# A change to a kernel

A Trainium2 kernel in Tile. Each change is traced through the code before it is run; then its result is given, and at the end why.

## The inputs

From the reference program:

~~~python
D_MODEL = 1024
BATCH = 1
SEQ = 256
DEPTH = 1
GRID_W = 64
CTX_LEN = 256
HEAD_DIM = 64
NA_HEADS = 8
NA_WIN_R = 8
NA_WIN_C = 16
GQA_HEADS = 8
GQA_KV_HEADS = 2
Q_BLOCK = 128
ROPE_THETA = 10000.0
N_EXPERTS = 32
TOP_K = 4
D_FF = D_MODEL
SWIGLU_LIMIT = 7.0
SWIGLU_ALPHA = 1.702
EXPERT_BLOCK = 128
NORM_EPS = 1e-6
NA_WIDTH = NA_HEADS * HEAD_DIM
GQA_WIDTH = GQA_HEADS * HEAD_DIM
GQA_KV_WIDTH = GQA_KV_HEADS * HEAD_DIM
IN_SPLITS = (NA_WIDTH, NA_WIDTH, GQA_KV_WIDTH, GQA_KV_WIDTH, NA_WIDTH, GQA_WIDTH, D_MODEL, D_MODEL)
KV_COLS = 2 * NA_WIDTH + 2 * GQA_KV_WIDTH
IN_COLS = sum(IN_SPLITS)
CHUNK = 64
GLA_HEADS = 4
GLA_DK = 64
GLA_DV = 128
GLA_LOWRANK = 16
GLA_TAU = 16.0
FOX_HEADS = 8
FOX_HD = 64
D_FF_2 = 2816
CONV_W = 3
EPS = 1e-6
GLA_WIDTH = GLA_HEADS * GLA_DV
FOX_WIDTH = FOX_HEADS * FOX_HD
IN_COLS_2 = sum(IN_SPLITS_2)
IN_OFFSETS = tuple(int(v) for v in np.cumsum(IN_SPLITS_2)[:-1])
_drawn_inputs = setup_inputs
def setup_inputs(seed=0):
    out = dict(first_inputs(seed))
    for name, value in second_inputs(seed + 1).items():
        if name != "x":
            out[name + "_2"] = value
    return out
def setup_inputs(seed=0):
    import zlib
    import numpy as np
    out = dict(_drawn_inputs(seed))
    spreads = {}
    factors = {'g_post_ffn': 2.977,
     'rpb': 3.609,
     'g_qnorm': 4.543,
     'g_knorm': 4.834,
     'b_router': 2.822,
     'b_gu': 6.633,
     'b_dn': 8.0,
     'norm_mix_g_2': 3.873,
     'gla_alpha_b_2': 3.783,
     'gla_out_norm_g_2': 8.0,
     'fox_q_norm_g_2': 8.0,
     'fox_k_norm_g_2': 8.0,
     'gate_b_2': 3.987,
     'norm_ffn_g_2': 12.512,
     'conv_b_2': 17.303,
     'norm_final_g_2': 7.811}
    for name, (base, spread) in spreads.items():
        noise = np.random.default_rng([zlib.crc32(name.encode()), seed]).standard_normal(out[name].shape)
        drawn = base * np.exp(spread * noise) if base else spread * noise
        out[name] = __import__('jax').numpy.asarray(drawn.astype(out[name].dtype))
    for name, factor in factors.items():
        out[name] = (out[name] * factor).astype(out[name].dtype)
    return out
~~~

## The kernel

This version passes the check below. Parts that the changes do not touch are left out, as marked.

~~~python
import math
from contextlib import ExitStack
from itertools import chain
import concourse.bass as bass
import concourse.tile as tile
from concourse import mybir
from concourse.masks import make_identity
from concourse._compat import with_exitstack
F32 = mybir.dt.float32
F32R = mybir.dt.float32r
BF16 = mybir.dt.bfloat16
I32 = mybir.dt.int32
# ... lines 13 to 20 left out
D = 1024
KD = D // P
T = 256
NT = T // P
# ... lines 25 to 62 left out
        for key in keys:
# ... lines 64 to 73 left out
        whole = math.prod(shape[1:]) * mybir.dt.size(dtype) % LINE == 0
        pool = self.large if self.at.setdefault(tag or name, whole) else self.small
        return pool.tile(shape, dtype, tag=tag or name, name=name, **more)
class Halves:
    def __init__(self, pool, dtype, tags, name):
        self.tiles = [pool.tile([P, KD // 2, T], dtype, tag=tags[n], name=f"{name}{n}") for n in range(2)]
    def __getitem__(self, at):
        p, k, t = at
        if isinstance(k, slice):
            return self.tiles[2 * k.start // KD][p, :, t]
        return self.tiles[2 * k // KD][p, k % (KD // 2), t]
def run(steps):
    for _ in steps:
        pass
def weave(main, steps, side, n):
    done = 0
    for u, _ in enumerate(main):
        while done * steps < n * (u + 1) and u < steps:
            next(side, None)
            done += 1
@with_exitstack
def kernel_body(ctx: ExitStack, tc: tile.TileContext, i: dict, out: bass.AP, dbg=None, upto=99, n_experts=NE):
    nc = tc.nc
    ctx.enter_context(tc.manual_schedule())
    def show(name, ap):
        if dbg is not None and name in dbg:
            nc.gpsimd.dma_start(out=dbg[name], in_=ap)
    const = Lined(ctx, tc, name="const", bufs=1, fill=96)
    whi = Lined(ctx, tc, name="whi", bufs=2)
    wring = Lined(ctx, tc, name="wring", bufs=RING, fill=64)
    dpool = ctx.enter_context(tc.tile_pool(name="dpool", bufs=1, space=DRAM))
    ring = Ring(nc)
    w_mod = i["w_mod"][0]
    w_in = i["w_in"][0]
    wmr = w_mod.rearrange("(p k) c -> k p c", k=KD)
    def add_mod(g, ks=range(KD)):
        for k in ks:
            ring.add(("mod", g, k), [P, 2048], wmr[k, :, g * 2048 : (g + 1) * 2048])
    def add_cols(key, w, c0, cols, first=0):
        wv = w.rearrange("(k p) c -> p k c", p=P)
        for g in range(first, cols // 256):
            ring.add((key, g), [P, KD, 256], wv[:, :, c0 + g * 256 : c0 + (g + 1) * 256])
    def add_out(key, w, g):
        ring.add((key, g), [P, 4, 512], w.rearrange("(k p) c -> p k c", p=P)[:, :, g * 512 : (g + 1) * 512])
    wm0 = w_mod.rearrange("(p k) c -> p k c", k=KD)
    for c in range(2):
        for n in range(4):
            c0 = n % 2 * D + c * 512
            ring.add(("mod", c, n, 0), [P, 4, 512], wm0[:, n // 2 * 4 : n // 2 * 4 + 4, c0 : c0 + 512])
        if c == 0:
            wv = w_in.rearrange("(k p) c -> p k c", p=P)
            ring.add(("qa", 0), [P, KD, 256], wv[:, :, 1280:1536])
    add_cols("qa", w_in, 1280, 512, 1)
    for key, c0, cols in ( ("ka", 0, 512), ("va", 512, 512), ("kvb", 1024, 256), ("qb", 1792, 512)):
        add_cols(key, w_in, c0, cols)
    wg = w_in.rearrange("(k p) c -> p k c", p=P)
    for g in range(4):
        ring.add(("ga", g), [P, KD, 256], wg[:, :, 2304 + g * 256 : 2560 + g * 256])
        add_mod(1, range(2 * g, min(2 * g + 2, 7)))
    for g in range(4):
        ring.add(("gb", g), [P, KD, 256], wg[:, :, 3328 + g * 256 : 3584 + g * 256])
        add_mod(*((1, (7,)), (2, (0, 1)), (2, (2, 3)), (2, (4,)))[g])
    for g in range(2):
        add_out("woa", i["w_out_a"][0], g)
        add_mod(2, ((5, 6), (7,))[g])
    for g in range(2):
        add_out("wob", i["w_out_b"][0], g)
    add_cols("wo", i["w_o"][0], 0, D)
    for e in range(n_experts):
        for k in range(KD):
            ring.add(("gu", e, k), [P, 2048], i["w_gu"][0, e, k * P : (k + 1) * P, :])
        for k in range(4):
            ring.add(("dn", e, k), [P, 2, D], i["w_dn"][0, e, 2 * k * P : (2 * k + 2) * P, :].rearrange("(k p) c -> p k c", p=P))
    n_moe = len(ring.plan)
    w_in2 = i["w_in_2"][0]
    for key, c0, cols in (("fq", 1552, 512), ("fk", 2064, 512), ("fv", 2576, 512), ("gv", 512, 512), ("gqk", 0, 512), ("gr", 1024, 512),
                          ("gg", 3096, 1024), ("gf", 4120, 1024)):
        add_cols(key, w_in2, c0, cols)
    for key in ("w_fox_branch_2", "w_gla_branch_2"):
        for g in range(2):
            add_out(key, i[key][0], g)
    add_cols("wo2", i["w_out_2"][0], 0, D)
    wup = i["w_up_2"][0].rearrange("(k p) c -> p k c", p=P)
    wdn = i["w_down_2"][0].rearrange("(k p) c -> p k c", p=P)
    NG = DFF2 // 256
    for g in range(NG + 1):
        for n, key in enumerate(("ua", "uv")):
            if g < NG:
                ring.add((key, g), [P, KD, 256], wup[:, :, n * DFF2 + g * 256 : n * DFF2 + (g + 1) * 256])
        if g:
            ring.add(("wd", g - 1), [P, 2, D], wdn[:, 2 * g - 2 : 2 * g, :])
    x_sb = const.tile([P, NT, D], F32, tag="x_sb", name="x_sb")
    ident = const.tile([P, P], F32, name="ident")
    mhalf = const.tile([P, 16], F32, name="mhalf")
    nc.vector.memset(mhalf, -0.5)
    w_tok = const.tile([P, NT, NE], F32, name="w_tok")
    place = const.tile([P, NT, NE], F32, tag="place", name="place")
    counts = const.tile([P, NE], I32, name="counts")
    iota_f = const.tile([P, T], F32, name="iota_f")
    pick = const.tile([32 * 3, NE], BF16, name="pick")
    colT = const.tile([P, P], F32, name="colT")
    moe = ExitStack()
    mid = Lined(moe, tc, name="mid", bufs=1)
    short = ExitStack()
    early = Lined(short, tc, name="early", bufs=1)
    wide = ExitStack()
    pw_ = Lined(wide, tc, name="wide", bufs=1, fill=32, side="right")
# ... lines 181 to 217 left out
    h_f = [pool.tile([P, KD, T], F32, tag=tag, name=f"h_f{tag}") for pool, tag in ((early, "qp"), (mid, "va"))]
    def squares(n):
        junk = early.tile([P, D], F32, tag="bias", name=f"junk{n}")
        nc.scalar.activation(out=junk, in_=(x_sb, ctx_sb)[n // 2][:, n % 2, :], func=AF.Square, accum_out=sums[:, n : n + 1])
# ... lines 222 to 275 left out
    bias_t = early.tile([P, 8, 6, 64], F32, tag="bias", name="bias_t")
# ... lines 277 to 297 left out
    def position_bias():
        bias_r = [pp.tile([P, 24, 64], F32, tag=tag, name=f"bias_r{tag}") for tag in ("qb", "kvqb")]
# ... lines 300 to 310 left out
    def expert_biases():
# ... lines 312 to 314 left out
        for r in range(3):
# ... lines 316 to 318 left out
            if r < 2:
                nc.vector.tensor_tensor(out=bf[:, 0:768], in0=bf[:, 0:768], in1=sl[:, 0:768], op=ALU.subtract)
            nc.gpsimd.dma_start(out=bgu_dr[32 * r : 32 * r + 32, :].rearrange("e (q c) -> (e q) c", q=4), in_=sl[:, 0:512])
            nc.gpsimd.dma_start(out=bdn_dr[32 * r : 32 * r + 32, :].rearrange("e (q c) -> (e q) c", q=4), in_=sl[:, 512:768])
    dense_keys = [key for key, _, _ in ring.plan if key[0] not in ("mod", "gu", "dn")]
    splits, ahead_of = {}, [0, 0]
    def split_steps(lows):
        n, end = ahead_of
        if n == end or dense_keys[n] not in ring.tiles:
            return
        key = dense_keys[n]
# ... lines 330 to 334 left out
        for q in range(4):
            wq, hq, lq = (a[:, 512 * q : 512 * q + 512] for a in flat)
            nc.scalar.copy(hq, wq)
            def low(eng=nc.vector, q=q, wq=wq, hq=hq, lq=lq):
                eng.tensor_tensor(out=lq, in0=wq, in1=hq.bitcast(F32), op=ALU.subtract)
                if q == 3:
                    ring.done(key)
            if lows is None:
                low()
            else:
                lows.append(low)
            if q == 3:
                splits[key] = (hi, lo)
                ahead_of[0] += 1
            yield q == 3
    under_way, in_use = [], []
    def split_next(steps=4, lows=None):
        for _ in range(steps):
            if ahead_of[0] >= ahead_of[1]:
                return
            if not under_way:
                if len(splits) + len(in_use) > 1:
                    return
                under_way.append(split_steps(lows))
            if next(under_way[0], True):
                under_way.clear()
    def load_split(key, steps=4):
        while key not in splits:
            split_next(1)
        hi, lo = splits.pop(key)
        in_use[:] = [key]
        split_next(steps)
        def at(k, c0, c1):
            return hi[:, k, c0:c1], lo[:, k, c0:c1]
        return at
    later = []
    def run_later():
        todo = later[:]
        later.clear()
        for f in todo:
            f()
    def mm3(ps, a, b, first, last):
        (ah, al), (bh, bl) = a, b
        nc.tensor.matmul(ps, ah, bh, start=first, stop=False)
        nc.tensor.matmul(ps, ah, bl, start=False, stop=False)
        nc.tensor.matmul(ps, al, bh, start=False, stop=last)
    def dense_T(key, cols, acts, emit, spread=False, first=0):
        for g in range(first, cols // 256):
            w = load_split((key, g), 2 if spread else 4)
            for b in range(2):
                ps = ps_a.tile([P, 512], F32, tag="a", name=f"ps_{key}_{g}_{b}")
                for n, (hi, lo) in enumerate(acts):
                    for k in range(KD):
                        mm3(ps[:, n * T : (n + 1) * T], w(k, b * P, (b + 1) * P), (hi[:, k, :], lo[:, k, :]), k == 0, k == KD - 1)
                        if spread and k == KD // 2 - 1:
                            split_next(1)
                            yield
                emit(2 * g + b, ps[:, : len(acts) * T])
                split_next(1 if spread else 2)
                yield
    def dense_tok(key, cols, acts, emit, order=None, spread=False):
        w = {}
        for g, t in order or [(g, t) for g in range(cols // 256) for t in range(NT * len(acts))]:
# ... lines 398 to 405 left out
            split_next(2)
            run_later()
            yield
    ahead_of[1] = dense_keys.index(("fq", 0))
# ... lines 410 to 429 left out
    def modulated_low(r, k, eng):
        hi, lo = (h[:, k, :] for h in h_hl[r])
        eng.tensor_tensor(out=lo, in0=h_f[r][:, k, :], in1=hi.bitcast(F32), op=ALU.subtract)
# ... lines 433 to 450 left out
    run(first_products(0))
# ... lines 452 to 466 left out
    def attention(name, q_of, kT, v_of, tiles, bias, out_of):
# ... lines 468 to 479 left out
        def likely(u, ps):
# ... lines 481 to 483 left out
            if bias is not None:
                bias(h, t, ps)
            nc.vector.tensor_reduce(out=mx[:, 0:1], in_=ps[:, :n], axis=AX.X, op=ALU.max, negate=True)
            pr = pp.tile([P, 512], F32, tag="pr", name=f"p_{name}{u}", bufs=3)
            nc.scalar.activation(out=pr[:, :n], in_=ps[:, :n], func=AF.Exp, bias=mx[:, 0:1], accum_out=mx[:, 1:2])
# ... lines 489 to 508 left out
        def values(j):
            po = ps_a.tile([P, 512], F32, tag="a", name=f"o_{name}{j}")
            for kt in range(tiles(NT - 1)):
                c0 = min(t for t in range(NT) if tiles(t) > kt) * P
                for e in range(2):
                    nc.tensor.matmul(po[64 * e : 64 * e + 64, c0:T], v_of(2 * j + e, kt), pts[2 * j + e][:, kt, c0:],
                                     start=(kt == 0), stop=(kt == tiles(NT - 1) - 1))
            del pts[2 * j], pts[2 * j + 1]
            o_hi, o_lo = out_of()
            nc.scalar.copy(o_hi[:, j, :], po[:, 0:T])
            nc.vector.tensor_tensor(out=o_lo[:, j, :], in0=po[:, 0:T], in1=o_hi[:, j, :].bitcast(F32), op=ALU.subtract)
# ... lines 520 to 536 left out
    v_a = mid.tile([P, 4, 512], F32, tag="va", name="v_a")
# ... lines 538 to 554 left out
    next(beside)
    for b in first_products(1):
        if b == 0:
            split_next()
        emit_q(b, ps_q[b][:, :T])
    for n, _ in enumerate(dense_T("qa", 512, [h_x], emit_q, first=1)):
# ... lines 561 to 563 left out
    for n, _ in enumerate(dense_T("ka", 512, [h_x, h_c], lambda cb, ps: nc.scalar.copy(kT_a[:, cb, :], ps))):
        for _ in range(2 if n else 0):
            next(beside, None)
    v_steps = dense_tok("va", 512, [h_x, h_c], lambda t, c, ps: nc.scalar.copy(v_a[:, t, c], ps))
    for _ in range(6):
        next(v_steps)
        next(beside, None)
    run(beside)
    kvqb = pp.tile([P, 2, 4, 256], F32, tag="kvqb", name="kvqb")
    kvb = kvqb[:, 0]
    qb = kvqb[:, 1].rearrange("p (t a) c -> p t (a c)", t=NT)
# ... lines 575 to 585 left out
    nc.gpsimd.tensor_tensor(out=w24l, in0=w24, in1=w24h.bitcast(F32), op=ALU.subtract)
    q_b = pp.tile([P, 4, T], F32, tag="qb", name="q_b")
# ... lines 588 to 618 left out
    def positions():
        for t in range(4):
            src = kvb[:, t, 0:P].rearrange("p (h d) -> p h d", d=HD)
# ... lines 622 to 637 left out
        for t in range(NT):
            qn = roped(qb[:, t, :].rearrange("p (h d) -> p h d", d=HD), 8, t, 0, f"q{t}",
# ... lines 640 to 649 left out
    def mod_rows():
        mrows = mid.tile([P, 4, 512], F32, tag="va", name="mrows")
# ... lines 652 to 657 left out
    def mods():
# ... lines 659 to 672 left out
        for g in (1, 2):
# ... lines 674 to 685 left out
            else:
                finish(2, row)
                ring.widen(mid, "va", 1, n_moe)
            yield
    mod_steps = mods()
    def side_a():
        yield from v_steps
        yield from dense_tok("kvb", 256, [h_x, h_c], lambda t, c, ps: nc.scalar.copy(kvb[:, t, c], ps))
        turns = positions()
        for _ in dense_tok("qb", 512, [h_x], lambda t, c, ps: nc.scalar.copy(qb[:, t, c], ps)):
            next(turns)
            yield
        for n, _ in enumerate(dense_T("ga", D, [h_x], gate(tga))):
            next(turns, None)
            if n < 7:
                next(mod_steps)
            yield
        run(turns)
# ... lines 704 to 709 left out
    run(side)
# ... lines 711 to 716 left out
    def merge(key, o, gate, then, spread=False):
        for g in range(2):
            w = load_split((key, g), 2 if spread else 4)
            for c2 in range(2):
                for b in range(2):
# ... lines 722 to 729 left out
                    split_next(1)
                    yield
    def both(ga, gb, yh, yl):
        def then(c):
            nc.vector.tensor_tensor(out=gb[:, c, :], in0=gb[:, c, :], in1=ga[:, c, :], op=ALU.add)
            nc.scalar.copy(yh[:, c, :], gb[:, c, :])
            nc.gpsimd.tensor_tensor(out=yl[:, c, :], in0=gb[:, c, :], in1=yh[:, c, :].bitcast(F32), op=ALU.subtract)
        return then
    def side_b():
        next(mod_steps)
# ... lines 740 to 742 left out
        for gen in (dense_T("gb", D, [h_x], gate(tgb), spread=True), merge("woa", o_of(0), tga, None, spread=True)):
            for n, _ in enumerate(gen):
                if n % 2:
                    next(mod_steps, None)
# ... lines 747 to 750 left out
    weave(attention("b", lambda h, t: q_b[half(h), h // 2, t * P : (t + 1) * P], lambda h: kT_b[half(h), h // 4, :],
                    lambda h, kt: kvb[:, kt, P + (h // 4) * HD : P + (h // 4 + 1) * HD], lambda t: 4, None, lambda: o_of(1)), 18, side, 25)
    run(side)
# ... lines 754 to 760 left out
    run(merge("wob", o_of(1), tgb, both(tga, tgb, *y_hl)))
    att.close()
    more = Lined(moe, tc, name="more", bufs=MORE)
    ring.widen(more, "ring", MORE, n_moe)
    ring.pump()
    emoe = ExitStack()
    mp0 = Lined(emoe, tc, name="moe0", bufs=1)
    pw = [mp0.tile([P, NT, 3 * CAP], F32, name=f"pw{n}") for n in range(2)]
    nc.gpsimd.memset(pw[1], 0.0)
    btab = mp0.tile([96, 3 * D], BF16, name="btab")
    nc.gpsimd.dma_start(out=btab[:, 0 : 2 * D], in_=bgu_dr)
    nc.gpsimd.dma_start(out=btab[:, 2 * D :], in_=bdn_dr)
    def select(e, blk, name):
        slots = iota_f[:, blk * CAP : (blk + 1) * CAP]
        one = mp0.tile([P, NT, CAP], BF16, tag="one" + name[0], name=f"one{name}", bufs=2 if name[0] == "e" else 1)
        for t in range(NT):
            nc.vector.tensor_scalar(out=one[:, t, :], in0=slots, scalar1=place[:, t, e : e + 1], scalar2=None, op0=ALU.is_equal)
        return one
    mix = ExitStack()
    pp = Lined(mix, tc, name="mix", bufs=1)
    h2 = const.tile([P, NT, D], F32, tag="hy", name="h2")
    h2T = pp.tile([P, KD, T], F32, name="h2T")
    ysum = pp.tile([P, NT, 4], F32, name="ysum")
    yr = pp.tile([P, NT, 4], F32, name="yr")
    halves = [slice(0, 512), slice(512, 1024)]
    fold = pp.tile([P, NE], F32, name="fold")
    nc.vector.tensor_reduce(out=fold, in_=ident.rearrange("p (q e) -> p e q", e=NE), axis=AX.X, op=ALU.add)
    parts = mp0.tile([P, NT, 3, D], BF16, name="parts")
    def residual(t):
        nc.vector.tensor_reduce(out=yr[:, t, 0:1], in_=ysum[:, t], axis=AX.X, op=ALU.add)
        rstd_of(yr[:, t, 0:1], yr[:, t, 0:1], 1, 1.0 / D, 4.0 * EPS)
        yield
        for n, c in enumerate(halves):
            nc.vector.scalar_tensor_tensor(out=x_sb[:, t, c], in0=h2[:, t, c], scalar=yr[:, t, 0:1], in1=x_sb[:, t, c], op0=ALU.mult, op1=ALU.add)
            jk = pp.tile([P, 512], F32, tag="jk", name=f"jx{t}{n}", bufs=2)
            nc.scalar.activation(out=jk, in_=x_sb[:, t, c], func=AF.Square, accum_out=yr[:, t, 1 + n : 2 + n])
        yield
        nc.vector.tensor_tensor(out=h2[:, t, :], in0=x_sb[:, t, :], in1=tables[2], op=ALU.mult)
        nc.vector.tensor_tensor(out=yr[:, t, 1:2], in0=yr[:, t, 1:2], in1=yr[:, t, 2:3], op=ALU.add)
        rstd_of(yr[:, t, 1:2], yr[:, t, 1:2], 1, 1.0 / D)
        yield
        for c in halves:
            nc.vector.scalar_tensor_tensor(out=h2[:, t, c], in0=h2[:, t, c], scalar=yr[:, t, 1:2], in1=tables[1][:, c], op0=ALU.mult, op1=ALU.add)
            yield
        pts = []
        for a in range(2):
            pts.append(ps_t.tile([P, 4, P], F32, tag="t", name=f"ph{t}{a}"))
            for b in range(4):
                nc.tensor.transpose(pts[a][:, b, :], h2[:, t, (4 * a + b) * P : (4 * a + b + 1) * P], ident)
        yield
        for a in range(2):
            nc.scalar.copy(h2T[:, 4 * a : 4 * a + 4, t * P : (t + 1) * P], pts[a])
        yield
    def in_parts(t):
        r = h2[:, t, :]
        nc.scalar.copy(parts[:, t, 0, :], r)
        yield
        nc.vector.tensor_tensor(out=r, in0=r, in1=parts[:, t, 0, :], op=ALU.subtract)
        yield
        nc.scalar.copy(parts[:, t, 1, :], r)
        yield
        nc.vector.tensor_tensor(out=parts[:, t, 2, :], in0=r, in1=parts[:, t, 1, :], op=ALU.subtract)
        yield
    def emit_y(t, c, ps):
        g = c.start // 256
        nc.vector.tensor_tensor(out=h2[:, t, c], in0=ps, in1=tables[0][:, c], op=ALU.mult)
        jk = pp.tile([P, 512], F32, tag="jk", name=f"jk{g}{t}", bufs=2)
        nc.scalar.activation(out=jk[:, :256], in_=ps, func=AF.Square, accum_out=ysum[:, t, g : g + 1])
    rows = [residual(t) for t in range(NT)]
    last_two = [(2, 0), (3, 0), (2, 1), (3, 1)]
    for n, _ in enumerate(dense_tok("wo", D, [tuple(y_hl)], emit_y, [(0, 0), (0, 1), (1, 0), (1, 1)] + last_two)):
        if n == 5:
            next(rows[0])
            next(rows[0])
        elif n == 6:
            next(rows[0])
    wide.close()
    for tag in ("whi", "wlo"):
        ring.widen(whi, tag, 2, n_moe - 4)
    more2 = Lined(moe, tc, name="more2", bufs=MORE2, fill=32, side="right")
    ring.widen(more2, "ring", MORE2, n_moe)
    ring.pump()
    top = pp.tile([P, NT, 8], F32, name="top")
    idx = pp.tile([P, NT, 8], U32, name="idx")
    wt = pp.tile([P, NT, 4], F32, name="wt")
    rs = pp.tile([P, NT, 4], F32, name="rs")
    one4 = pp.tile([P, NT, 4, NE], F32, name="one4")
    lg = pp.tile([P, NT, NE], F32, name="lg")
    mask_b = pp.tile([P, NT, NE], BF16, name="mask_b")
    def route(t):
        ps = ps_a.tile([P, 512], F32, tag="a", name=f"ps_r{t}")
        for k in range(KD):
            q = k % 4
            nc.tensor.matmul(ps[32 * q : 32 * q + 32, :P], w_r[:, k, :], h2T[:, k, t * P : (t + 1) * P], start=(k < 4), stop=(k >= 4))
        lgT = pp.tile([P, P], F32, name=f"lgT{t}")
        nc.scalar.copy(lgT, ps[:, :P])
        yield
        ps = ps_a.tile([P, 512], F32, tag="a", name=f"ps_lg{t}")
# ... lines 859 to 866 stand in the diff
        with nc.allow_low_precision("zeros and ones are exact in bfloat16"):
            nc.vector.tensor_reduce(out=mask_b[:, t, :], in_=one4[:, t].rearrange("p j e -> p e j"), axis=AX.X, op=ALU.add)
        yield
# ... lines 870 to 876 stand in the diff
    ps_p = ps_a.tile([P, NT + 1, NE], F32, tag="a", name="ps_p")
    nc.tensor.matmul(ps_p[:, 0, :], tri_b, mask_b[:, 0, :], start=True, stop=True)
    nc.tensor.matmul(ps_p[:, 1, :], ones_b, mask_b[:, 0, :], start=True, stop=False)
    nc.tensor.matmul(ps_p[:, 1, :], tri_b, mask_b[:, 1, :], start=False, stop=True)
    nc.tensor.matmul(ps_p[:, 2, :], ones_b, mask_b[:, 0, :], start=True, stop=False)
# ... lines 882 to 891 stand in the diff
        nc.vector.tensor_tensor(out=one4[:, t], in0=one4[:, t], in1=wt[:, t, :].rearrange("p (j o) -> p j o", o=1).to_broadcast([P, 4, NE]), op=ALU.mult)
    nc.vector.tensor_reduce(out=w_tok, in_=one4.rearrange("p t j e -> p t e j"), axis=AX.X, op=ALU.add)
    if dbg is not None:
        show("x1", x_sb)
        show("w_tok", w_tok)
        show("place", place)
    mix.close()
    psp.close()
    if upto < 4:
        return
    mp = Lined(emoe, tc, name="moe", bufs=1)
    ps_u = emoe.enter_context(tc.tile_pool(name="ps_u", bufs=1, space=PSUM))
    ps_y = emoe.enter_context(tc.tile_pool(name="ps_y", bufs=1, space=PSUM))
# ... lines 905 to 911 stand in the diff
        for t in range(NT):
            for q in range(3):
                for k in range(KD):
                    nc.tensor.matmul(px[:, k, :], parts[:, t, q, k * P : (k + 1) * P], one[:, t, :],
                                     start=(t == 0 and q == 0 and k == 0), stop=(t == NT - 1 and q == 2 and k == KD - 1))
        xe = mp.tile([P, KD, CAP], F32, tag="xe" + name[0], name=f"xe{name}")
        nc.scalar.copy(xe, px)
        return xe
    def slot_weights(w, e, blk, groups):
        slots = iota_f[:, blk * CAP : (blk + 1) * CAP]
        for t in range(NT):
            for c in groups:
                nc.vector.tensor_scalar(out=w[:, t, c * CAP : (c + 1) * CAP], in0=slots, scalar1=place[:, t, e : e + 1],
                                        scalar2=w_tok[:, t, e : e + 1], op0=ALU.is_equal, op1=ALU.mult)
    def turn_weights(w, name):
        pt = ps_x.tile([P, 2, T], F32, tag="x", name=f"pw{name}")
        for c in range(2):
            for t in range(NT):
                nc.tensor.transpose(pt[:, c, t * P : (t + 1) * P], w[:, t, c * CAP : c * CAP + P], ident)
        sw = mp.tile([P, 2, T], F32, tag="sw" + name[0], name=f"sw{name}", bufs=1)
        nc.vector.tensor_copy(sw, pt)
        return sw
    def up(e, xe, name, release=False):
        pg = ps_u.tile([P, 512], F32, tag="g", name=f"pg{name}")
        pl = ps_u.tile([P, 512], F32, tag="l", name=f"pl{name}")
        sel = pick[:, e : e + 1].to_broadcast([96, CAP])
        for ch in range(4):
            nc.tensor.matmul((pg, pl)[ch // 2][64 * (ch % 2) : 64 * (ch % 2) + 64, :], sel, btab[:, ch * 512 : (ch + 1) * 512],
                             start=True, stop=False)
        def products(k, chunks):
            w = ring.get(("gu", e, k))
            for ch in chunks:
                nc.tensor.matmul((pg, pl)[ch // 2][64 * (ch % 2) : 64 * (ch % 2) + 64, :], xe[:, k, :], w[:, ch * 512 : (ch + 1) * 512],
                                 start=False, stop=(k == KD - 1))
            if release and 3 in chunks:
                ring.done(("gu", e, k))
        for k in range(KD // 2):
            products(k, range(4))
        for chunks in ((0, 1), (2, 3)):
            for k in range(KD // 2, KD):
                products(k, chunks)
        g = mp.tile([P, 512], F32, tag="g", name=f"g{name}", bufs=1)
        s = mp.tile([P, 512], F32, tag="s", name=f"s{name}", bufs=1)
        a = mp.tile([P, 512], F32, tag="act", name=f"a{name}")
        nc.vector.tensor_scalar_min(g, pg, 7.0)
        nc.scalar.activation(out=s, in_=g, func=AF.Sigmoid, scale=1.702)
        nc.vector.tensor_tensor(out=g, in0=g, in1=s, op=ALU.mult)
        for c in (slice(0, 256), slice(256, 512)):
            nc.vector.tensor_scalar(out=a[:, c], in0=pl[:, c], scalar1=7.0, scalar2=-7.0, op0=ALU.min, op1=ALU.max)
            nc.vector.scalar_tensor_tensor(out=a[:, c], in0=a[:, c], scalar=1.0, in1=g[:, c], op0=ALU.add, op1=ALU.mult)
# ... lines 962 to 968 left out
            nc.scalar.copy(aT[:, 2 * c : 2 * c + 2], pt[:, 2 * c : 2 * c + 2])
        return aT
    def down(e, aT, at, release=False):
        sel = pick[:, e : e + 1].to_broadcast([96, CAP])
        for c in range(2):
            nc.tensor.matmul(at[c], sel, btab[:, 2048 + c * 512 : 2048 + (c + 1) * 512], start=True, stop=False)
        for k in range(KD):
            w = ring.get(("dn", e, k // 2))
            for c in range(2):
                nc.tensor.matmul(at[c], aT[:, k % 4, 64 * (k // 4) : 64 * (k // 4) + 64],
                                 w[:, k % 2, c * 512 : (c + 1) * 512], start=False, stop=(k == KD - 1))
            if release and k % 2:
                ring.done(("dn", e, k // 2))
    def scatter_steps(sw, yb, name):
        for t in range(NT):
            for c in range(2):
                po = ps_o.tile([P, 512], F32, tag="o", name=f"po{name}{t}{c}")
                nc.tensor.matmul(po, sw[:, c, t * P : (t + 1) * P], yb[c], start=True, stop=True)
                sl = y[:, t, c * 512 : (c + 1) * 512]
                nc.vector.tensor_tensor(out=sl, in0=po, in1=sl, op=ALU.add)
                yield
    def scatter(*args):
        run(scatter_steps(*args))
    def overflow(e):
        def block(b):
            name = f"v{e}_{b}"
            xe = gather(e, b, name)
            slot_weights(pw[1], e, b, (0, 2))
            a = up(e, xe, name)
            sw = turn_weights(pw[1], name)
            aT = turn_act(a, name)
            py = ps_o.tile([P, 512], F32, tag="o", name=f"py{name}")
            down(e, aT, [py[64 * c : 64 * c + 64, :] for c in range(2)])
            yb = mp.tile([P, 512], F32, tag="ybv", name=f"yb{name}")
            nc.scalar.copy(yb, py)
            scatter(sw, [yb, yb], name)
        n = nc.values_load(counts[0:1, e : e + 1], min_val=0, max_val=T)
        with tc.If(n > CAP):
            block(1)
            with tc.If(n > 2 * CAP):
                block(2)
                block(3)
    NX = n_experts
    xs_ = {}
    gains = const.tile([P, 2, D], F32, tag="tab", name="gains")
    def row_to_all(dst, row):
        nc.gpsimd.dma_start(out=dst, in_=row.to_broadcast([P, D]))
    def last_tables():
        row_to_all(gains[:, 0, :], mod_dr[3:4, :])
        row_to_all(gains[:, 1, :], i["norm_mix_g_2"])
# ... lines 1019 to 1031 stand in the diff
        act = up(e, xs_.pop(e), f"e{e}", release=True)
        pre_gather(e + 1, one)
        if last_one:
            run(spread)
            sw = turn_weights(pw[0], f"e{e}")
        elif not odd and e:
            sw = turn_weights(pw[0], f"e{e}")
            spread = scatter_steps(sw, yb, f"e{e}")
        act_T = turn_act(act, f"e{e}")
        if not odd and e:
            slot_weights(pw[0], e, 0, (0, 2))
        if last_one:
            last_tables()
            ring.pump()
        if not odd:
            py = [ps_y.tile([P, 512], F32, tag=f"y{c}", name=f"py{e}_{c}") for c in range(2)]
        rows = [slice(64 * (odd ^ c), 64 * (odd ^ c) + 64) for c in range(2)]
# ... lines 1049 to 1061 stand in the diff
        for n, c in enumerate(halves):
            nc.scalar.activation(out=junk[n], in_=y[:, t, c], func=AF.Square, accum_out=ysq[:, t, n : n + 1])
    def y_gained(t, eng):
        eng.tensor_tensor(out=y[:, t, :], in0=y[:, t, :], in1=gains[:, 0, :], op=ALU.mult)
    def y_rstd(t):
        nc.vector.tensor_tensor(out=ysq[:, t, 2:3], in0=ysq[:, t, 0:1], in1=ysq[:, t, 1:2], op=ALU.add)
        rstd_of(ysq[:, t, 3:4], ysq[:, t, 2:3], 1, 1.0 / D)
    def y_added(t):
        for c in halves:
            nc.vector.scalar_tensor_tensor(out=x_sb[:, t, c], in0=y[:, t, c], scalar=ysq[:, t, 3:4], in1=x_sb[:, t, c], op0=ALU.mult, op1=ALU.add)
    lows = []
    stm = const.tile([P, NT, 6], F32, tag="place", name="stm")
    junk = lambda name: [ps_u.tile([P, 512], F32, tag="gl"[n], name=f"{name}{n}") for n in range(2)]
    def x_squares(t, st, junk):
        for n, c in enumerate(halves):
            nc.scalar.activation(out=junk[n], in_=x_sb[:, t, c], func=AF.Square, accum_out=st[:, t, n : n + 1])
    def norm_rstd(t, st, parts):
        nc.vector.tensor_reduce(out=st[:, t, 4:5], in_=st[:, t, 0:parts], axis=AX.X, op=ALU.add)
        rstd_of(st[:, t, 5:6], st[:, t, 4:5], 1, 1.0 / D)
    def lows_next(*engines):
        for eng in engines:
            lows.pop(0)(eng)
# ... lines 1084 to 1105 stand in the diff
    moe.close()
    if upto < 5:
        return
    post = ExitStack()
    pp = Lined(post, tc, name="post", bufs=1, fill=96)
    psp = ExitStack()
    ps_a = psp.enter_context(tc.tile_pool(name="ps_a2", bufs=3, space=PSUM))
    ps_t = psp.enter_context(tc.tile_pool(name="ps_t2", bufs=2, space=PSUM))
    ps_s = psp.enter_context(tc.tile_pool(name="ps_s2", bufs=3, space=PSUM))
    ring.pump()
    def norm_T(gains, hi, lo, name, st):
        def of(t):
            xs = [pp.tile([P, 512], F32, tag="pr", name=f"n{name}{t}{a}", bufs=3) for a in range(2)]
            for a, c in enumerate(halves):
                nc.vector.scalar_tensor_tensor(out=xs[a], in0=x_sb[:, t, c], scalar=st[:, t, 5:6], in1=gains[:, c], op0=ALU.mult, op1=ALU.mult)
            yield
            pts = []
            for a in range(2):
                pt = (ps_t, ps_s)[t].tile([P, 4, P], F32, tag="ts"[t], name=f"pn{name}{t}{a}")
                for b in range(4):
                    nc.tensor.transpose(pt[:, b, :], xs[a][:, b * P : (b + 1) * P], ident)
                h, l = (v[:, 4 * a : 4 * a + 4, t * P : (t + 1) * P] for v in (hi, lo))
                nc.scalar.copy(h, pt)
                pts.append((pt, h, l))
            yield
            for pt, h, l in pts:
                nc.vector.tensor_tensor(out=l, in0=pt, in1=h.bitcast(F32), op=ALU.subtract)
            yield
        steps = [of(t) for t in range(NT)]
        return lambda t: next(steps[t])
    hh = Halves(pp, F32R, ("hh0", "hh1"), "hh")
    hl = Halves(pp, F32R, ("hl0", "hl1"), "hl")
# ... lines 1138 to 1152 stand in the diff
        for g in range(2):
            nc.sync.dma_start(out=fg[64 * g : 64 * g + 64, n : n + 1], in_=i[name].rearrange("o d -> d o"))
    q_f = pp.tile([P, 4, T], F32, tag="A", name="q_f")
    muls, turns = [], []
    def flush(todo):
        for f in todo[:]:
            f()
            todo.remove(f)
    def emit_fox(which, dst):
        def emit(t, c, ps):
            flush(turns)
            flush(muls)
            j0 = c.start // P
            src = pp.tile([P, 256], F32, tag="fx", name=f"fx{which}{t}{j0}", bufs=3)
            sq = pp.tile([P, 256], F32, tag="sq", name=f"sq{which}{t}{j0}", bufs=2)
            nc.scalar.copy(src, ps)
            sv = src.rearrange("p (h d) -> p h d", d=HD)
            r = head_rstd(sv, 4, f"f{which}{t}{j0}", sq)
            def scaled():
                nc.gpsimd.tensor_tensor(out=sv, in0=sv, in1=r.rearrange("p (h o) -> p h o", o=1).to_broadcast([P, 4, HD]), op=ALU.mult)
                turns.append(turned)
            def turned():
                pt = ps_t.tile([P, 4, P], F32, tag="t", name=f"pfx{which}{t}{j0}")
                for j in range(2):
                    nc.tensor.transpose(pt[:, j, :], src[:, j * P : (j + 1) * P], ident)
                nc.scalar.mul(dst[:, j0 : j0 + 2, t * P : (t + 1) * P], pt[:, 0:2, :], fg[:, which : which + 1])
            muls.append(scaled)
        return emit
    k_f = pp.tile([P, 4, T], F32, tag="kf", name="k_f")
    v_f = pp.tile([P, NT, 512], F32, name="v_f")
    gv_ = pp.tile([P, NT, 512], F32, name="gv_")
    gr = pp.tile([P, NT, 512], F32, name="gr")
    gT = pp.tile([P, 4, T], F32, name="gT")
    nar = pp.tile([P, T], F32, name="nar")
    la = pp.tile([P, NT, 264], F32, name="la")
    lf = la[:, :, 256:264]
    cq = pp.tile([P, NT, 8], F32, name="cq")
    fb0 = const.tile([P, 8, P], F32, tag="tab2", name="fb0")
    fb1 = const.tile([P, 8, 2, P], F32, tag="tab", name="fb1")
    def decays():
        pn = ps_s.tile([P, 512], F32, tag="s", name="pn")
        for k in range(KD):
            mm3(pn[0:32, 0:T], (w24h[:, k, :], w24l[:, k, :]), (hh[:, k, :], hl[:, k, :]), k == 0, k == KD - 1)
        nc.scalar.copy(nar[0:32, :], pn[0:32, 0:T])
        yield
        pz = ps_s.tile([P, NT, 256], F32, tag="s", name="pz")
        for t in range(NT):
            nc.tensor.matmul(pz[:, t, :], nar[:, t * P : (t + 1) * P], w2, start=True, stop=True)
        pf = ps_s.tile([P, NT, P], F32, tag="s", name="pf")
        for t in range(NT):
# ... lines 1203 to 1209 left out
        nc.scalar.activation(out=e, in_=e, func=AF.Exp, scale=-1.0)
        nc.scalar.activation(out=e, in_=e, func=AF.Ln, bias=1.0)
        nc.vector.scalar_tensor_tensor(out=la, in0=z, scalar=0.0, in1=e, op0=ALU.min, op1=ALU.subtract)
# ... lines 1213 to 1230 left out
        nc.vector.tensor_tensor(out=fb0, in0=mask, in1=fb1[:, :, 0, :], op=ALU.subtract)
        nc.scalar.mul(fb1[:, :, 0, :], fb1[:, :, 0, :], -1.0)
        yield
        nc.vector.tensor_tensor(out=fb1[:, :, 1, :], in0=mask, in1=fb1[:, :, 1, :], op=ALU.subtract)
# ... lines 1235 to 1240 left out
    first = dense_tok("fq", 512, [h_x], emit_fox(0, q_f), [(0, 0), (1, 0), (0, 1), (1, 1)])
    ahead_of[1] = dense_keys.index(("fk", 0))
    norm(1)
    next(first)
    next(first)
# ... lines 1246 to 1248 left out
    next(first)
    ahead_of[1] = len(dense_keys)
# ... lines 1251 to 1275 left out
    for n, _ in enumerate(first):
        if n == 0:
            next(dec_steps)
    for n, _ in enumerate(dense_tok("fk", 512, [h_x], emit_fox(1, k_f))):
        if n in (0, 2):
            next(dec_steps)
    for n, _ in enumerate(dense_tok("fv", 512, [h_x], lambda t, c, ps: nc.scalar.copy(v_f[:, t, c], ps))):
        flush(turns if n else muls)
        next(dec_steps, None)
    for _ in dense_tok("gv", 512, [h_x], lambda t, c, ps: nc.scalar.copy(gv_[:, t, c], ps)):
        next(dec_steps, None)
    run(dec_steps)
    tgg = const.tile([P, KD, T], F32, tag="hy", name="tgg")
    tgf = pp.tile([P, KD, T], F32, tag="B", name="tgf")
    def gates(dst, n):
        return lambda cb, ps: nc.scalar.activation(out=dst[:, cb, :], in_=ps, func=AF.Tanh, scale=0.5, bias=gbh[:, 8 * n + cb : 8 * n + cb + 1])
# ... lines 1292 to 1304 left out
    run(side)
    sg_hi = pp.tile([P, 4, T], F32R, tag="sgh", name="sg_hi")
    sg_lo = pp.tile([P, 4, T], F32R, tag="sgl", name="sg_lo")
    def linear_attention():
# ... lines 1309 to 1315 left out
        last = pp.tile([P, 2, 4], F32, name="last")
        dec = pp.tile([P, 2, 4], F32, name="dec")
        IT = 1.0 / 16.0
        nc.scalar.mul(last, pb_.rearrange("p j (c l) -> p j c l", l=64)[:, :, :, 63], IT)
        for j in range(2):
            for c in range(4):
                nc.scalar.activation(out=ebl[:, j, 64 * c : 64 * c + 64], in_=pb_[:, j, 64 * c : 64 * c + 64], func=AF.Exp,
                                     scale=-IT, bias=last[:, j, c : c + 1])
        nc.scalar.activation(out=dec, in_=last, func=AF.Exp)
        nc.scalar.activation(out=ebp, in_=pb_, func=AF.Exp, scale=IT)
        nc.scalar.activation(out=ebn, in_=pb_, func=AF.Exp, scale=-IT)
# ... lines 1327 to 1392 left out
        for t, (o, _) in enumerate(outs):
# ... lines 1394 to 1398 left out
            nc.vector.tensor_tensor(out=sg_lo[:, :, sl], in0=pt, in1=sg_hi[:, :, sl].bitcast(F32), op=ALU.subtract)
# ... lines 1400 to 1404 left out
    for n, _ in zip(SIDE_G, linear_attention()):
        for _ in range(n):
            next(side)
    run(side)
# ... lines 1409 to 1413 left out
    run(merge("w_gla_branch_2", (sg_hi, sg_lo), tgg, both(tgf, tgg, y_hi, y_lo)))
# ... lines 1415 to 1417 left out
    def emit_x(t, c, ps):
# ... lines 1419 to 1421 left out
        nc.scalar.activation(out=jk, in_=x_sb[:, t, c], func=AF.Square, accum_out=xsq[:, t, g : g + 1])
# ... lines 1423 to 1425 left out
    ahead_of[1] = dense_keys.index(("ua", 0))
    for n, _ in enumerate(dense_tok("wo2", D, [(y_hi, y_lo)], emit_x, [(0, 0), (0, 1), (1, 0), (1, 1)] + last_two)):
        if n == 6:
            norm(0)
            ahead_of[1] = len(dense_keys)
            split_next(2)
            ahead_of[1] = ahead_of[0]
    ahead_of[1] = len(dense_keys)
# ... lines 1434 to 1464 left out
    for g in range(NG + 1):
        if g < NG:
# ... lines 1467 to 1469 left out
            for b, ps in up2("ua", g) if g else enumerate(firsts):
                j = 2 * g + b
                nc.scalar.activation(out=cv[:, b, :], in_=ps, func=AF.Identity, scale=convw[:, 2, j : j + 1], bias=colT[:, 24 + j : 25 + j])
# ... lines 1473 to 1476 left out
            for b, ps in up2("uv", g):
                nc.vector.tensor_tensor(out=cv[:, b, :], in0=cv[:, b, :], in1=ps, op=ALU.mult)
                nc.scalar.copy(ah[:, b, :], cv[:, b, :])
                nc.vector.tensor_tensor(out=al[:, b, :], in0=cv[:, b, :], in1=ah[:, b, :].bitcast(F32), op=ALU.subtract)
# ... lines 1481 to 1485 left out
    def last_sums(t):
        for c, cs in enumerate(halves):
            nc.vector.tensor_tensor(out=x_sb[:, t, cs], in0=acc[t][c], in1=x_sb[:, t, cs], op=ALU.add)
            jk = pp.tile([P, 512], F32, tag="pr", name=f"jo{t}{c}", bufs=3)
            nc.scalar.activation(out=jk, in_=x_sb[:, t, cs], func=AF.Square, accum_out=fs[:, t, c : c + 1])
# ... lines 1491 to 1507 left out
    next(out0)
    last_rstd(1)
    run(out0)
    run(last_out(1))
# ... lines 1512 to 1554 left out
~~~

## The check

Each version is built for the chip and then run in the instruction-level simulator with its race detector on. The run must end, and the outputs must be finite and agree with the reference within bounds. A version can fail by a data race, a semaphore race, a deadlock, NaN or inf, wrong values, a read of memory that it has not written, or a refusal by the build. The simulator fills memory that was never written with NaN and refuses most reads of bytes that still belong to an earlier tile. Tile gives a tile its slot at its first write; tiles of one tag take their slots in the order in which the code first writes them, while other ready work may be reordered; a deadlock over slots is found when the kernel is built.

## Change 1, to the kernel above

~~~diff
--- before.py
+++ after.py
@@ -859,8 +859,6 @@
         nc.tensor.matmul(ps[:, :NE], lgT, fold, start=True, stop=True)
         nc.vector.tensor_tensor(out=lg[:, t, :], in0=ps[:, :NE], in1=b_r, op=ALU.add)
         nc.vector.max(out=top[:, t, :], in_=lg[:, t, :])
-        nc.vector.tensor_scalar_mul(rs[:, t, 0:1], top[:, t, 0:1], -1.0)
-        nc.scalar.activation(out=wt[:, t, :], in_=top[:, t, 0:4], func=AF.Exp, bias=rs[:, t, 0:1], accum_out=rs[:, t, 1:2])
         nc.vector.max_index(out=idx[:, t, :], in_max=top[:, t, :], in_values=lg[:, t, :])
         nc.vector.tensor_tensor(out=one4[:, t], in0=iota_f[:, 0:NE].rearrange("p (o e) -> p o e", o=1).to_broadcast([P, 4, NE]),
                                 in1=idx[:, t, 0:4].rearrange("p (j o) -> p j o", o=1).to_broadcast([P, 4, NE]), op=ALU.is_equal)
@@ -870,7 +868,7 @@
     routes = [route(t) for t in range(NT)]
     splits3 = [in_parts(t) for t in range(NT)]
     (x0, x1), (r0, r1), (p0, p1) = rows, routes, splits3
-    for step in (x0, x1, x0, x0, x1, x0, x1, r0, p0, x1, x1, r0, p1, x1, x1, p0, r1, p0, p1, p1, r1):
+    for step in (x0, x1, x0, x0, x1, x0, x1, r0, p0, p0, x1, x1, r0, p1, x1, x1, p1, p0, r1, p1, r1):
         next(step)
     ring.widen(const, "tab", 1, n_moe - 12)
     ring.pump()
@@ -882,10 +880,11 @@
     nc.tensor.matmul(ps_p[:, 2, :], ones_b, mask_b[:, 1, :], start=False, stop=True)
     nc.vector.scalar_tensor_tensor(out=place, in0=ps_p[:, 0:NT, :], scalar=1.0, in1=mask_b, op0=ALU.add, op1=ALU.mult)
     nc.vector.tensor_scalar_add(place, place, -1.0)
+    first = select(0, 0, "e0")
     nc.vector.tensor_copy(counts, ps_p[:, 2, :])
-    first = select(0, 0, "e0")
-    run(p0)
-    run(p1)
+    nc.vector.tensor_scalar_mul(rs[:, :, 0:1], top[:, :, 0:1], -1.0)
+    for t in range(NT):
+        nc.scalar.activation(out=wt[:, t, :], in_=top[:, t, 0:4], func=AF.Exp, bias=rs[:, t, 0:1], accum_out=rs[:, t, 1:2])
     nc.vector.reciprocal(rs[:, :, 2:3], rs[:, :, 1:2])
     for t in range(NT):
         nc.vector.tensor_scalar_mul(wt[:, t, :], wt[:, t, :], rs[:, t, 2:3])
@@ -905,7 +904,7 @@
     ps_x = emoe.enter_context(tc.tile_pool(name="ps_x", bufs=2, space=PSUM))
     ps_o = emoe.enter_context(tc.tile_pool(name="ps_o", bufs=2, space=PSUM))
     y = const.tile([P, NT, D], F32, tag="hy", name="y")
-    nc.vector.memset(y, 0.0)
+    nc.gpsimd.memset(y, 0.0)
     def gather(e, blk, name, one=None):
         one = select(e, blk, name) if one is None else one
         px = ps_x.tile([P, KD, CAP], F32, tag="x", name=f"px{name}")
@@ -1019,13 +1018,12 @@
     def pre_gather(e, one=None):
         if e < NX:
             xs_[e] = gather(e, 0, f"e{e}", one)
+    pre_gather(0, first)
     yb, sw = None, None
     spread = iter(())
     for e in range(NX):
         odd, last_one = e % 2, e == NX - 1
         overflow(e)
-        if e == 0:
-            pre_gather(0, first)
         one = None if last_one else select(e + 1, 0, f"e{e + 1}")
         if odd or not e:
             slot_weights(pw[0], e, 0, (1,) if odd else (0, 2))
@@ -1049,13 +1047,15 @@
         down(e, act_T, [py[c][rows[c], :] for c in range(2)], release=True)
         next(spread, None)
         next(spread, None)
+        if last_one:
+            ahead_of[1] = len(dense_keys)
+            in_use.clear()
+            split_next()
         if odd:
             yb = [mp.tile([P, 512], F32, tag=f"yb{c}", name=f"yb{e}_{c}") for c in range(2)]
             for c in range(2):
                 (nc.scalar.copy, nc.vector.tensor_copy)[c](yb[c], py[c])
     spread = scatter_steps(sw, yb, f"e{e}")
-    ahead_of[1] = len(dense_keys)
-    in_use.clear()
     last = spread
     ysq = const.tile([P, NT, 4], F32, name="ysq")
     def y_squares(t, junk):
@@ -1084,22 +1084,17 @@
     next(last)
     next(last)
     y_squares(0, junk("jy0"))
-    split_next(4, lows)
+    split_next(3, lows)
     y_rstd(0)
-    q0, q1 = lows[:2]
-    del lows[:2]
-    lows_next(nc.gpsimd, nc.gpsimd)
     y_gained(0, nc.vector)
     y_added(0)
-    split_next(1, lows)
     x_squares(0, stm, junk("jx0"))
     next(last)
+    next(last)
+    y_squares(1, junk("jy1"))
+    split_next(1, lows)
     norm_rstd(0, stm, 2)
-    next(last)
-    split_next(1, lows)
-    y_squares(1, junk("jy1"))
-    y_gained(1, nc.gpsimd)
-    split_next(2, lows)
+    lows_next(nc.vector)
     if dbg is not None:
         show("x2", x_sb)
     emoe.close()
@@ -1138,15 +1133,14 @@
     norm = norm_T(gains[:, 1, :], hh, hl, "m", stm)
     norm(0)
     y_rstd(1)
-    q0()
-    q1()
     norm(0)
+    y_gained(1, nc.vector)
     norm(0)
-    lows_next(nc.gpsimd, nc.gpsimd)
     y_added(1)
     x_squares(1, stm, [pp.tile([P, 512], F32, tag="pr", name=f"jx1{n}", bufs=3) for n in range(2)])
     lows_next(nc.vector, nc.vector)
     norm_rstd(1, stm, 2)
+    lows_next(nc.vector)
     h_x = (hh, hl)
     fg = pp.tile([P, 2], F32, name="fg")
     for n, name in enumerate(("fox_q_norm_g_2", "fox_k_norm_g_2")):
~~~

### Trace

1. Hunks in order.
- H1: the negated maximum `rs[:, t, 0:1]` and the Exp into `wt`, `rs[:, t, 1:2]` leave `route`.
- H2: new order of generator steps; touches `h2` (tag "hy"), `h2T`, `parts`, ps_t, ps_a.
- H3: `select(0, 0, "e0")` moves before the `counts` copy; `run(p0)`, `run(p1)` go; the H1 work reappears for both t.
- H4: the memset of `y` moves to GpSimd.
- H5: `pre_gather(0, first)` moves before `overflow(0)`; tags "onee", "x" (ps_x), "xee".
- H6: the window opening, `in_use.clear()` and a new `split_next()` move into the last expert trip; `whi` tags, ring tiles.
- H7: tail reordered; split steps and `lows` recounted; ps_u tags "g", "l", ps_o tag "o".
- H8: `q0`, `q1` and two GpSimd lows go; `y_gained(1)` runs on VectorE; one more `lows_next`.

2. H1 and H3, writers before readers. `top[:, t, :]` is written by `nc.vector.max` in step 2 of each route, and both routes finish inside the tuple. `rs[:, :, 0:1]` is [P, 2, 1] from `top[:, :, 0:1]`, both SBUF fp32. The Exp reads `rs[:, t, 0:1]` and writes `rs[:, t, 1:2]`, which the reciprocal reads next. `select` reads `place` after its `tensor_scalar_add`. `counts` still comes from `ps_p[:, 2, :]`. Every read has its writer ahead of it.

3. H2, step counts. `residual` yields 7 times: 1, 1, 1, 2 halves, transposes, copies. Row 0 gets 3 steps in the "wo" loop, and the tuple holds x0 four times: 7. x1 appears seven times. r0 and r1 appear twice each, p0 four times and p1 four times, matching `in_parts`. The old tuple had p0 and p1 three times, with `run` doing the fourth. No generator is overdrawn, and part 2 is written for both t, so removing `run` loses nothing.

4. H2, does `in_parts` overwrite `h2` too early? Step 2 of `in_parts(t)` subtracts in place on `h2[:, t, :]`. Positions: x0 steps 4, 5, 6, 7 sit at 1, 3, 4, 6; p0 steps 1, 2 sit at 9, 10, after the transposes at 4. x1 step 3 is at 7, steps 4, 5 at 11, 12, steps 6, 7 at 14, 15. p1 step 1 is at 13, after both halves; p1 step 2 is at 17, after the transposes at 14. r1 step 1 at 19 reads `h2T` for t = 1, written at 15. Data order holds.

5. H2, PSUM slots. Tag "t": ph00, ph01 are written at 4 and read at 6, before ph10, ph11 at 14. Tag "a": ps_r0, ps_lg0, ps_r1, ps_lg1 are each read in the step that writes them. No slot waits on a later instruction.

6. H4. `y` is an SBUF tile, which GpSimd can write. It takes the "hy" slot of `h2`, whose last readers are p0 step 3/4 and p1 step 4, all earlier in the code. Tile orders the memset after them and before the add in `scatter_steps`. The memset still precedes the first `tc.If`. The suspicion of a stale slot closes there.

7. H5. `first` is written in H3; `parts` is complete by step 3. `gather(0, 0, "e0", first)` writes px (tag "x", 2 bufs) and copies it to `xe` at once, so px is free before `overflow(0)`. `xe` with tag "xee" now lives across the `If`, whose blocks use tags "xev" and "onev". For e = 1 onward this pattern is in the printed loop: `pre_gather(e + 1, one)` precedes `overflow(e + 1)`, with disjoint tags. `xs_.pop(0)` finds its entry.

8. H6, state at e = 31. `ahead_of[0]` equals the index of ("fq", 0). After `in_use.clear()`, `len(splits) + len(in_use)` is 0, so `split_steps(None)` starts. If ("fq", 0) is in `ring.tiles`, q = 0..3 run with each low issued at once on VectorE, `ring.done` at q = 3, and `splits` holds one key. Is the key fetched? `ring.pump()` ran under `if last_one:` before `down`, when experts up to 30 and all ("gu", 31, k) were done; only four "dn" tiles stand ahead of ("fq", 0) in the plan. `Ring`, RING and some of the widenings are left out.

9. H6, slots of hi and lo. `ring.widen(whi, tag, 2, n_moe - 4)` lends the "whi"/"wlo" slots to plan entries up to a limit of n_moe − 4, which is the index of ("dn", 31, 0). Entries below it end with ("gu", 31, 7), whose last reader is the matmul in `up`, before this point in code. Should a "dn" tile hold such a slot, its readers in `down(..., release=True)` also precede the new `split_next()`. For their slots the ScalarE copies therefore wait on earlier TensorE work. The ScalarE neighbour `nc.scalar.copy(yb[0], py[0])` queues behind them and forms no cycle.

10. H7 and H8, count of `lows`. Old code: 4+1+1+2 = 8 steps give 8 lows; pops are 2+2+2+2 = 8. New code: `split_next(3, lows)` starts ("fq", 1), since `len(splits)` is 1, not above 1, and appends q0..q2. `split_next(1, lows)` appends q3 and registers the key. Pops: 1 in H7, then 2 and 1 in H8, total 4 against 4 appended. No pop meets an empty list, provided step 8 completed ("fq", 0). If it had not, the key would still be missing at `split_next(3, lows)` and a pop would meet an empty list.

11. Is ("fq", 1) in `ring.tiles` at `split_next(3, lows)`? If not, the generator returns and a pop fails at build. In the old code this key was needed at `split_next(1, lows)` with no printed `ring.pump()` between `if last_one:` and that line, so both keys are likely issued by the end of the last `down`. New code needs no later pump.

12. Are all lows issued before use? The last `lows_next(nc.vector)` precedes `first = dense_tok("fq", ...)`, so `lo` is fully written. Order q0..q3 is kept, and `ring.done` comes last.

13. H7 and H8, data order on `y` and `x_sb`. Scatter steps: (0,0), (0,1), `y_squares(0)`, `y_rstd(0)`, `y_gained(0)`, `y_added(0)`, `x_squares(0)`. Then (1,0), (1,1), `y_squares(1)`, `y_rstd(1)`, `y_gained(1)`, `y_added(1)`, `x_squares(1)`, `norm_rstd(1)`. Squares read `y` before the gain is applied, and the gain precedes the add. `norm_rstd(0)` precedes `norm(0)`. `gains` lives in `const`, so its use after `moe.close()` is valid. Junk tiles jy0, jx0, jy1 on "g"/"l" have one ScalarE writer each and are written in code order. `y_gained(1, nc.vector)` has both inputs in SBUF from partition 0.

14. Removed waits. The GpSimd lows and `y_gained(1, nc.gpsimd)` carried only Tile-made dependencies, which are regenerated for VectorE. No tile is added, so space is unchanged.

15. Weighing. No certain fault was found. The riskiest new access is the split of ("fq", 0) inside the last trip, writing lent `whi` slots; it is closed by its place after `down(e, act_T, ..., release=True)` and by the limit `n_moe - 4`. The remaining risk lies in the unprinted `Ring`. The forecast is a pass.

Verdict before the run: it passes the check (chance of passing: 85 in 100).

### Result

The version read memory that it had not written, or went out of bounds.

~~~text
RuntimeError: Attempt to read data for sbuf tensor parts_2978 (id: 282) accessed memory that's potentially conflicting with
  - o_0_1308 (line 76, id: 124)
~~~

## Trying a fix

The message says that a read of `parts` touches bytes still belonging to `o_0`, likely an attention output; line 76 is the shared `return pool.tile(...)`. So some bytes of `parts` were never written. `in_parts` has four steps, and only the fourth writes `parts[:, t, 2, :]`. The changed tuple holds `p0` at 9, 10, 18 and `p1` at 14, 17, 20: three each, not the four counted in step 3. The change also deletes `run(p0)` and `run(p1)`, which did the fourth. `gather` then reads part 2 as a matmul operand for `q` = 2. A repair must drain both generators before `pre_gather(0, first)`. Restoring the two runs after `select` keeps the new step order and the early selection. The other generators come out complete: `x0` 3 + 4, `x1` 7, `r0` and `r1` 2 each.

~~~diff
--- before.py
+++ after.py
@@ -882,4 +882,6 @@
     nc.vector.tensor_scalar_add(place, place, -1.0)
     first = select(0, 0, "e0")
+    run(p0)
+    run(p1)
     nc.vector.tensor_copy(counts, ps_p[:, 2, :])
     nc.vector.tensor_scalar_mul(rs[:, :, 0:1], top[:, :, 0:1], -1.0)
~~~

Each `run` executes the one remaining step, so part 2 exists for both `t` before the first gather. It reads `h2` before `y` takes the "hy" slot, and adds no tile beyond those of the working version. The remaining risk is a fault that the first one hid: the early gather across `overflow(0)`, or the split of ("fq", 0) in the last trip with the unprinted `Ring`. The four lows match four pops, so a pass is likely. Chance of passing: 88 in 100.

The patched version passed the check.

The run confirms the cause, and the patch cures it: the missing writes are issued, with nothing of the early selection or early gather given up. It was not run on a chip. "A repair must drain both generators before `pre_gather(0, first)`" is too strong: only the fourth step's write has to be issued before that gather. One more `p0` and one more `p1` at the tuple's end would also do. That `o_0` is an attention output is a guess at left-out lines.

## Why change 1 failed

A tile's allocation does not make its bytes readable: the check refuses most reads of bytes that still belong to an earlier tile. A Python generator issues nothing past its last `next`, so Tile sees no write of part 2 to order its read behind. Before the change, `run` drained whatever steps the tuple had left over.

By the code, a chip would be harmed too (not run): the matmuls would add stale bytes, read as BF16, into `px` for every expert.

The trace in hindsight. Step 3 went wrong at "p0 four times and p1 four times, matching `in_parts`", and so at "part 2 is written for both `t`" and "removing `run` loses nothing". Of the tuple's 21 entries, 4 `x0`, 7 `x1`, 2 `r0` and 2 `r1` take 15, which leaves 6 for `p0` and `p1`, not 8. The step had the old count of three right and had seen that `run` did the fourth step.

Step 7, "`parts` is complete by step 3", inherited the error. Step 6 named "p0 step 3/4 and p1 step 4" as last readers of `h2`; in the failing version step 4 is never issued, so they are the step 3 copies.

Steps 4 and 5 misplaced positions: `p1` step 1 is at 14, `x1` steps 6 and 7 at 15 and 16. The order they concluded still holds. Step 15 found no certain fault and placed the remaining risk in the unprinted `Ring`, while the missing write follows from the printed lines alone. The patched version passed, so no second fault showed.

To carry over. When a change deletes a `run(...)` that drained a generator or reorders a tuple of `next` steps, number the tuple's entries and compare each generator's count with its steps. Then check that every write its steps make, the last step's included, is still issued before the bytes it writes are read.
